# A change to a kernel

A Trainium2 kernel in raw Bass. Each change is traced through the code before it is run; then its result is given, and at the end why.

## The inputs

From the reference program:

~~~python
D_MODEL = 1024
BATCH = 1
SEQ = 512
DEPTH = 2
N_MIXERS = 2
N_GLA = (DEPTH + 1) // 2
N_POOL = DEPTH // 2
EPS = 1e-6
D_FF = 2816
GLA_HEADS = 4
GLA_KD = D_MODEL // 2
GLA_VD = D_MODEL
GLA_DK = GLA_KD // GLA_HEADS
GLA_DV = GLA_VD // GLA_HEADS
GATE_RANK = 16
GATE_TAU = 16.0
CHUNK = 64
POOL_WINDOWS = (2, 4, 8, 16)
POOL_GROUPS = len(POOL_WINDOWS)
POOL_GC = D_MODEL // POOL_GROUPS
MEM_LEN = 256
X_HEADS = 4
X_DH = D_MODEL // X_HEADS
kernel_name = "hybrid_gla_pool_macaron_memxattn"
_drawn_inputs = setup_inputs
def setup_inputs(seed: int = 0) -> dict:
    key = jax.random.key(seed)
    ks = iter(jax.random.split(key, 40))
    def nrm(shape, fan_in):
        return jax.random.normal(next(ks), shape, jnp.float32) * (fan_in ** -0.5)
    def gain(shape):
        return 1.0 + 0.02 * jax.random.normal(next(ks), shape, jnp.float32)
    def small(shape):
        return 0.01 * jax.random.normal(next(ks), shape, jnp.float32)
    D = D_MODEL
    return {
        "x": jax.random.normal(next(ks), (BATCH, SEQ, D), jnp.float32),
        "mem": jax.random.normal(next(ks), (BATCH, MEM_LEN, D), jnp.float32),
        "n_ffn1": gain((DEPTH, D)),
        "ffn1_w_gu": nrm((DEPTH, D, 2 * D_FF), D),
        "ffn1_w_down": nrm((DEPTH, D_FF, D), D_FF),
        "n_mix": gain((DEPTH, D)),
        "gla_w_in": nrm((N_GLA, D, 2 * GLA_KD + 2 * GLA_VD), D),
        "gla_w_g1": nrm((N_GLA, D, GATE_RANK), D),
        "gla_w_g2": nrm((N_GLA, GATE_RANK, GLA_KD), GATE_RANK),
        "gla_b_g": small((N_GLA, GLA_KD)),
        "gla_onorm": gain((N_GLA, GLA_DV)),
        "gla_w_out": nrm((N_GLA, GLA_VD, D), GLA_VD),
        "pool_w": nrm((N_POOL, POOL_GROUPS, POOL_GC, POOL_GC), POOL_GC),
        "pool_b": small((N_POOL, POOL_GROUPS, POOL_GC)),
        "pool_scale": gain((N_POOL, D)),
        "n_xattn": gain((DEPTH, D)),
        "n_mem": gain((DEPTH, D)),
        "x_w_q": nrm((DEPTH, D, D), D),
        "x_w_kv": nrm((DEPTH, D, 2 * D), D),
        "x_w_o": nrm((DEPTH, D, D), D),
        "n_ffn2": gain((DEPTH, D)),
        "ffn2_w_gu": nrm((DEPTH, D, 2 * D_FF), D),
        "ffn2_w_down": nrm((DEPTH, D_FF, D), D_FF),
        "n_final": gain((D,)),
    }
def setup_inputs(seed=0):
    import zlib
    import numpy as np
    out = dict(_drawn_inputs(seed))
    spreads = {}
    factors = {'n_ffn1': 4.032,
     'gla_b_g': 8.0,
     'gla_onorm': 5.109,
     'pool_b': 8.0,
     'pool_scale': 19.359,
     'n_xattn': 8.0,
     'n_mem': 8.0,
     'n_ffn2': 6.351,
     'n_final': 8.442}
    for name, (base, spread) in spreads.items():
        noise = np.random.default_rng([zlib.crc32(name.encode()), seed]).standard_normal(out[name].shape)
        drawn = base * np.exp(spread * noise) if base else spread * noise
        out[name] = __import__('jax').numpy.asarray(drawn.astype(out[name].dtype))
    for name, factor in factors.items():
        out[name] = (out[name] * factor).astype(out[name].dtype)
    return out
~~~

## The kernel

This version passes the check below. Parts that the changes do not touch are left out, as marked.

~~~python
from collections import namedtuple
from contextlib import ExitStack
import concourse.bass as bass
from concourse import mybir
F32 = mybir.dt.float32
F32R = mybir.dt.float32r
I32 = mybir.dt.int32
ALU = mybir.AluOpType
ACT = mybir.ActivationFunctionType
AX_X = mybir.AxisListType.X
P = 128
KB = 1024
def trunk(nc, io, out):
    _, SEQ, D = io.x.shape
    MEM = io.mem.shape[1]
    D_FF = io.ffn1_w_down.shape[1]
    T = SEQ // P
    C = D // P
    FC = D_FF // P
    HEADS = 4
# ... lines 21 to 25 left out
    DH = D // HEADS
    MT = MEM // P
# ... lines 28 to 34 stand in the diff
    HALF = FC // 2
    HALF_GROUPS = ((0, 6), (6, 5))
    KH, TH = C // 2, SEQ // 2
    PLAIN_FIRST = (4, 2, 2, 2)
    PRODUCTS = 7
    P1, P5, P6, P4, P2, P7, P3 = range(PRODUCTS)
# ... lines 41 to 46 left out
    DOWN_ORDER = (P1, P2, P5, P6, P3, P7, P4)
    DOWN_GROUPS = ((0, 4), (4, 4), (8, 3))
    DOWN_TILES = ((0, 2), (2, 2), (4, 2), (6, 2), (8, 2), (10, 1))
    PER = len(DOWN_TILES)
    LAST_TILE = PER * PRODUCTS
# ... lines 52 to 55 left out
    at, slot_end, slot_rows, area, loaded, mixed_slots, mixed_first = {}, [], [], [], [], [], {}
# ... lines 57 to 59 left out
    def place(name, parts, outs, rows=0, mixed=False, loads=1):
        at[name] = Place(len(slot_end), placed["parts"], placed["outs"])
# ... lines 62 to 72 left out
    def seven(n):
        return RUNS[n] == 1
# ... lines 75 to 79 left out
        for part in range(RUNS[n]):
# ... lines 81 to 100 left out
        for pair in range(4):
# ... lines 102 to 115 left out
        for pair in range(4):
# ... lines 117 to 130 left out
        for pair in range(4):
# ... lines 132 to 137 left out
        for pair in range(2):
# ... lines 139 to 152 left out
    def mixed_end(n, part):
        return mixed_first[n, part] + mixed_count(n, part)
# ... lines 155 to 163 left out
        return sum(not seven(i) for i in range(n))
    def tile(i, q):
        return PER * DOWN_ORDER.index(i) + q
# ... lines 167 to 170 left out
    def down_part(n):
        return PARTS if n == 3 else at["tile", n, 0].part
# ... lines 173 to 181 left out
    TRANSFERS = transfers_before(len(mixed_slots))
    H_BASE = {0: 0, 1: 8, 2: 16, 3: 24, 4: 32, 6: 40, 7: 48}
    ctx = ExitStack()
    with ctx:
        def sb(name, shape, dt=F32):
            return ctx.enter_context(nc.sbuf_tensor(name, shape, dt))
        def sem(name):
            return ctx.enter_context(nc.semaphore(name))
# ... lines 190 to 198 stand in the diff
        TURNED = (0, 2)
        o_scratch = nc.dram_tensor("o_scratch", [len(TURNED), T, DV, P], F32).ap()
# ... lines 201 to 205 left out
        raw = sb("raw", [P, 2, C, COLS])
        w_hi, w_lo = sb("w_hi", [P, 2, C, COLS], F32R), sb("w_lo", [P, 2, C, COLS], F32R)
        rms = sb("rms", [P, SEQ])
# ... lines 209 to 211 left out
        with nc.sbuf_tensor("acc_parts", [P, 2, SEQ], F32R) as acc_parts:
# ... lines 213 to 239 left out
        def region(name, offset, shape, dt=F32):
            with ExitStack() as e:
                if offset:
                    e.enter_context(nc.sbuf_tensor(f"below_{name}", [P, offset // 4], F32))
                return e.enter_context(nc.sbuf_tensor(name, shape, dt))
# ... lines 245 to 249 left out
        s_hi, s_lo = region("s_hi", 0, [P, 4, KH, TH], F32R), region("s_lo", 16 * KB, [P, 4, KH, TH], F32R)
# ... lines 251 to 254 left out
        half_hi, half_lo = region("half_hi", 44 * KB, [P, HALF, SEQ], F32R), region("half_lo", 66 * KB, [P, HALF, SEQ], F32R)
# ... lines 256 to 260 left out
        S = region("S", 52 * KB, [P, 2, DV])
# ... lines 262 to 294 left out
        def p_all_stored(n):
            by_act = sum(which in STORED_BY_ACT for which in BY_BLOCKS[:n + 1])
            if BY_BLOCKS[n] in STORED_BY_ACT:
# ... lines 298 to 304 stand in the diff
        def p_raw(h):
            return p_tok[:, h, :, :].rearrange("p t m -> p (t m)").rearrange("p (a s) -> p a s", a=MT)
        up = region("up", 0, [P, 4, PAD + SEQ])
# ... lines 308 to 313 left out
        band = region("band", 88 * KB, [P, 2, 2, BAND])
# ... lines 315 to 320 stand in the diff
        w_rest = region("w_rest", 32 * KB, [P, 3, SEQ])
        final_gain = region("final_gain", 38 * KB, [P, D])
        mid = region("mid", 44 * KB, [P, FC, SEQ])
        first_hi_forms = region("first_hi_forms", 88 * KB, [P, 4, TH], F32R)
        first_lo_forms = region("first_lo_forms", 92 * KB, [P, 4, TH], F32R)
# ... lines 326 to 328 left out
        ps = ctx.enter_context(nc.psum_tensor("ps", [P, 8, 512], F32))
# ... lines 330 to 350 left out
        sig = namedtuple("Semaphores", names)(*[sem(name) for name in names.split()])
        raw_loaded = [sem("raw_loaded_even"), sem("raw_loaded_odd")]
# ... lines 353 to 356 left out
        OPENED = 16
        T1_OPENED, T3_OPENED = 16 * len(rows), 112
        OUTER_LOADED = 16 * transfers_before(len(mixed_slots))
        FORM_SUMS = OPENED + 16 * len(FEEDS)
        TOKEN_SQUARES = ((0, 0), (0, 1), (1, 0), (1, 1), (1, 2), (1, 3), (0, 2), (0, 3))
        U4_SEEDED, C11_TAKEN, C22_READY, C12_TAKEN, C21_TAKEN, GATED = range(6)
# ... lines 363 to 370 stand in the diff
                return (sig.x_in_act if m % 2 else sig.x_in_dve), m // 2 + 1
            if f in AFTER_SEVEN:
# ... lines 373 to 427 left out
        def product_count(m, i):
            if i == P4 and first_of_run(m) or m == len(mixed_slots):
                return OPENED + PRODUCTS * m
# ... lines 431 to 444 stand in the diff
        RAW_AT = {(P1, 0): 0, (P1, 1): 1, (P2, 0): 2, (P2, 1): 3, (P3, 0): 4, (P3, 1): 5}
# ... lines 446 to 456 stand in the diff
            return x_scaled_odd if f in AFTER_SEVEN and kk % 2 else x_scaled
# ... lines 458 to 482 left out
        def down_form_source(n, k):
            i, q = DOWN_ORDER[k // PER], k % PER
            k0, nrows = DOWN_TILES[q]
            first = k0 + (HALF if i in (P2, P4, P3) else 0)
            return mid[:, first:first + nrows, row_tokens(n, i in (P4, P5, P6))]
# ... lines 488 to 506 left out
        def _(sp):
# ... lines 508 to 562 left out
            def load_ffn(n):
# ... lines 564 to 573 left out
                for part in range(RUNS[n]):
                    for s in run_slots(n, part):
# ... lines 576 to 578 left out
                        if w in mixed_slots and by_transfer(mixed_slots.index(w)):
# ... lines 580 to 582 left out
                              .then_inc(raw_loaded[w % 2], 16)
# ... lines 584 to 590 stand in the diff
# ... lines 591 to 643 left out
        def _(pool):
# ... lines 645 to 677 left out
            def store_x(m):
                pool.wait_ge(sig.x_blocks_ready, m - 3)
                to = x_scratch.rearrange("(b i) f -> i b f", i=32)
                for a in range(4):
                    f0 = m * P + 32 * a
                    pool.dma_start(to[:, :, f0:f0 + 32],
# ... lines 684 to 690 stand in the diff
            def add_squares(f, ms=None):
                for m in ms or range(C):
                    pool.wait_ge(sig.sq_ready, C * (f - 1) + m + 1)
                    if m == 0:
                        if f > 1:
                            pool.wait_ge(sig.norm_summed, f - 1)
                        if f == 2:
                            pool.wait_ge(sig.at_lo_ready, HEADS)
                        nc.gpsimd.tensor_copy(acc[:], sq[:, 0, :]).then_inc(sig.sq_added, 1)
                    else:
                        pool.wait_ge(sig.sq_added, C * (f - 1) + m)
                        nc.gpsimd.tensor_tensor(acc[:], acc[:], sq[:, m % 2, :], ALU.add).then_inc(sig.sq_added, 1)
# ... lines 703 to 714 left out
            def turn_x():
                to = x_scratch.rearrange("(b i) f -> i b f", i=32)
                for m in range(C):
# ... lines 718 to 720 left out
                    for a in range(4):
                        f0 = m * P + 32 * a
                        pool.dma_start(to[:, :, f0:f0 + 32],
                                       x_blocks[32 * a:32 * (a + 1), m % 4, :].rearrange("i (b j) -> i b j", j=32))\
                            .then_inc((sig.x_stored_even, sig.x_stored_odd)[m // 2 % 2], 16)
                for l in range(C + 2, mixed_count(3, 0)):
# ... lines 727 to 734 stand in the diff
                            .then_inc(sig.x_turned, 16)
# ... lines 736 to 749 left out
            def memory_store():
                columns_of = mem_scratch.rearrange("(b i) t -> i b t", i=32)
                for mt in range(MT):
                    pool.wait_ge(sig.blocks_ready, mt + 1)
                    for a in range(4):
                        tokens_of = slice(mt * P + 32 * a, mt * P + 32 * (a + 1))
                        pool.dma_start(columns_of[:, :, tokens_of],
                                       mem_blocks[32 * a:32 * (a + 1), mt, :].rearrange("i (b j) -> i b j", j=32))\
                            .then_inc(sig.mem_stored, 16)
# ... lines 759 to 768 left out
            def add_run(n, part):
                for l in range(2, mixed_count(n, part)):
                    add_outer(n, part, l)
# ... lines 772 to 812 left out
# ... lines 813 to 823 stand in the diff
# ... lines 824 to 827 left out
            pool.dma_start(rms_scratch.rearrange("t p -> (t p)").unsqueeze(0), rms[0:1, :]).then_inc(sig.tok_loaded, 16)
# ... lines 829 to 834 stand in the diff
            pool.wait_ge(sig.mem_stored, MT * 4 * 16)
            pool.wait_ge(sig.qin_ready, HEADS)
            pool.wait_ge(sig.decay_ready, HEADS)
# ... lines 838 to 865 left out
        def _(pe):
# ... lines 867 to 925 left out
            def norm(f):
# ... lines 927 to 937 left out
                last.then_inc(sig.norm_summed, 1)
            def down_ready(n, k):
                i, last_slot = DOWN_ORDER[k // PER], mixed_end(n, 0) - 1
                pe.wait_ge(sig.form_lo_ready, FORMS_DONE[n] + k + 1)
# ... lines 942 to 947 stand in the diff
                        pe.wait_ge(sig.mixed_dve_step, dve_step(last_slot, C21_TAKEN))
                    if i in (P6, P3, P7):
                        pe.wait_ge(sig.evacuated, evacuated_after(n, {P6: P1, P3: P5, P7: P6}[i]))
# ... lines 951 to 954 left out
            def down_by_token():
                for k, js in [(k, range(2)) for k in range(BY_BLOCK)] + [(k, (j,)) for j in range(2)
                                                                         for k in range(BY_BLOCK, LAST_TILE)]:
# ... lines 958 to 964 stand in the diff
                        for n in range(nrows):
                            last = down_three(to, (left_hi[:, n, ts], left_lo[:, n, ts]), (hi[:, n, :], lo[:, n, :]),
                                              i in (P1, P2, P5, P4) and (q, n) == (0, 0), (q, n) == (PER - 1, nrows - 1))
                        last.then_inc(sig.part_done, 1)
            def down_by_column(n):
                for k in range(LAST_TILE):
# ... lines 971 to 977 stand in the diff
                        for r in range(nrows):
                            last = down_three(to, (hi[:, r, cs], lo[:, r, cs]), (right_hi[:, r, :], right_lo[:, r, :]),
# ... lines 980 to 1067 left out
            def mixed_slot(n, part, l, j=None):
# ... lines 1069 to 1080 left out
                if m > 0:
# ... lines 1082 to 1089 stand in the diff
                block_product(n, m, P6, b)
# ... lines 1091 to 1400 left out
        def _(act):
            def hi_part(out_ap, in_ap, **kw):
                return nc.scalar.activation(out_ap, in_ap, ACT.Copy, **kw)
# ... lines 1404 to 1426 left out
            def scale_x(f, kk):
                n = KH * FEEDS.index(f) + kk
                act.wait_ge(*x_final(f, kk))
                if f in AFTER_SEVEN:
                    act.wait_ge(sig.form_lo_ready, FORMS_DONE[AFTER_SEVEN[f]] + tile(P7, PER))
                    if kk >= 2:
                        act.wait_ge(sig.x_sum_step, OPENED + 4 * (n - kk) + 3 * (kk - 1))
                elif kk > 0:
                    act.wait_ge(sig.x_sum_step, OPENED + 4 * n)
                elif n > 0:
                    act.wait_ge(sig.form_lo_ready, form_count(mixed_first[n // KH, 0], P4))
                hi_part(x_scaled_of(f, kk)[:], x[:, kk, :], scale=gain(f, kk)).then_inc(sig.x_scaled_ready, 1)
# ... lines 1439 to 1540 left out
            def opening():
# ... lines 1542 to 1547 left out
                for c in range(2):
                    act.wait_ge(sig.evacuated, at["gu", 0, 0].out + c + 1)
# ... lines 1550 to 1558 stand in the diff
                x_sums_hi(0, 3)
                split_next(at["gu", 0, 2].slot)
            def ffn(n, between=None):
# ... lines 1562 to 1569 left out
                for part in range(RUNS[n]):
# ... lines 1571 to 1577 left out
                    for pair in range(C // 2):
                        split_next(at["down", n, part, pair, 0].slot)
                        w = at["down", n, part, pair, 1].slot
                        if part == 1:
                            feed(f, 2 * pair)
                            feed(f, 2 * pair + 1)
# ... lines 1584 to 1593 stand in the diff
                i, q = DOWN_ORDER[k // PER], k % PER
                g, last_slot = q // 2, mixed_end(n, 0) - 1
# ... lines 1596 to 1612 left out
            def down_form_hi(n, k):
# ... lines 1614 to 1618 left out
                elif i in (P5, P4):
                    act.wait_ge(sig.mixed_dve_step, dve_step(last_slot, GATED))
# ... lines 1621 to 1633 stand in the diff
# ... lines 1634 to 1637 left out
# ... lines 1638 to 1648 stand in the diff
# ... lines 1649 to 1661 left out
            def feed_after_products(n):
# ... lines 1663 to 1666 left out
# ... lines 1667 to 1682 stand in the diff
# ... lines 1683 to 1697 left out
# ... lines 1698 to 1704 stand in the diff
# ... lines 1705 to 1716 left out
            def sums_hi(f):
                if f == SUM_FEEDS[0]:
                    hi_part(mean_r[:], mean_d[:])
                act.wait_ge(sig.sq_added, C * f)
                hi_part(acc_hi, acc[:]).then_inc(sig.acc_hi_ready, 1)
            def norm_roots(f):
                if f in SUM_FEEDS:
                    sums_hi(f)
                norm_root(f)
# ... lines 1726 to 1818 left out
            def memory_scale():
                act.wait_ge(sig.mem_loaded, 16)
                for mt in range(MT):
                    nc.scalar.activation(mem_blocks[:, mt, :], mem_tok[:, mt, :], ACT.Square,
                                         scale=float(D) ** -0.5, accum_out=mem_rms[:, mt:mt + 1])\
                      .then_inc(sig.mem_squared, 1)
                act.wait_ge(sig.mem_squared, MT)
                nc.scalar.activation(mem_rms[:], mem_rms[:], ACT.Sqrt, bias=eps[:]).then_inc(sig.mem_root, 1)
                act.wait_ge(sig.mem_rms_ready, 1)
                for mt in range(MT):
                    nc.scalar.activation(mem_tok[:, mt, :], mem_tok[:, mt, :], ACT.Copy,
                                         scale=mem_rms[:, mt:mt + 1]).then_inc(sig.mem_scaled, 1)
# ... lines 1831 to 1853 left out
            def band_split():
# ... lines 1855 to 1857 left out
# ... lines 1858 to 1864 stand in the diff
# ... lines 1865 to 1965 left out
            def gates_split():
                act.wait_ge(gates_loaded, 112)
                hi_part(g1_hi, g1[:].unsqueeze(2).broadcast_to([P, C, 3, RANK])).then_inc(sig.g_hi_ready, 1)
                hi_part(g2_all[:], g2[:]).then_inc(sig.g_hi_ready, 1)
# ... lines 1970 to 1994 left out
            scale_x(0, 0)
# ... lines 1996 to 2002 stand in the diff
# ... lines 2003 to 2093 left out
        def _(dve):
            def lo_part(out_ap, value, hi):
                return nc.vector.tensor_tensor(out_ap, value, hi.bitcast(F32), ALU.subtract)
# ... lines 2097 to 2159 left out
            def sum_x_first(f, kk):
                done = OPENED + 4 * KH * FEEDS.index(f) + 3 * kk
                low, high, sums, scaled = slice(0, TH), slice(TH, SEQ), x_sums_early[:, kk], x_scaled_of(f, kk)
                dve.wait_ge(sig.x_scaled_ready, OPENED + KH * FEEDS.index(f) + kk + 1)
                nc.vector.scalar_tensor_tensor(sums[:, 0, :], x[:, kk + KH, high], gain(f, kk + KH), scaled[:, high],
                                               ALU.mult, ALU.subtract).then_inc(sig.x_sum_step, 1)
                nc.vector.tensor_tensor(sums[:, 2, :], scaled[:, low], scaled[:, high], ALU.subtract)\
                  .then_inc(sig.x_sum_step, 1)
                dve.wait_ge(sig.x_sum_step, done + 1)
                nc.vector.scalar_tensor_tensor(sums[:, 1, :], sums[:, 0, :], -1.0, scaled[:, low],
                                               ALU.mult, ALU.subtract).then_inc(sig.x_sum_step, 1)
# ... lines 2171 to 2281 left out
                    nc.vector.tensor_tensor(t[:, s % 2, :], ps[:, at["gu", n, s].out % 4, :], rms[:], ALU.mult)\
# ... lines 2283 to 2378 left out
            def opening():
# ... lines 2380 to 2384 left out
                for c in range(2):
                    dve.wait_ge(sig.part_done, p0 + c + 1)
                    nc.vector.tensor_tensor(t[:, c, :], ps[:, (o0 + c) % 4, :], rms[:], ALU.mult)\
                      .then_inc(sig.evacuated, 1)
                sum_x(0, 1)
# ... lines 2390 to 2402 stand in the diff
                sum_columns(0)
# ... lines 2404 to 2407 left out
            def ffn(n, between=None):
# ... lines 2409 to 2416 left out
                for part in range(RUNS[n]):
# ... lines 2418 to 2420 left out
                    def residual(m):
# ... lines 2422 to 2427 left out
                        if part == 1:
# ... lines 2429 to 2436 stand in the diff
                    if seven(n):
                        down_products(n)
                        continue
                    for pair in range(C // 2):
# ... lines 2441 to 2446 left out
                        for m in (2 * pair, 2 * pair + 1):
                            residual(m)
                            if part == 1:
# ... lines 2450 to 2460 stand in the diff
                            band_split()
            def part(name, c):
                dve.wait_ge(sig.part_done, at[name].part + c + 1)
# ... lines 2464 to 2469 left out
            def sums_lo(f):
                dve.wait_ge(sig.acc_hi_ready, SUM_FEEDS.index(f) + 1)
                lo_part(acc_lo, acc[:], acc_hi).then_inc(sig.acc_lo_ready, 1)
            def norm_inverses(f):
                if f in SUM_FEEDS:
                    sums_lo(f)
                norm_inverse(f)
# ... lines 2477 to 2494 left out
            def spread_rms(f):
                dve.wait_ge(sig.rms_spread, SPREAD_FEEDS.index(f) + 1)
                nc.vector.tensor_copy(rms[:], ps[:, 4, :]).then_inc(sig.norm_ready, 1)
                dve.wait_ge(sig.norm_ready, RMS_FEEDS.index(f) + 1)
# ... lines 2499 to 2505 stand in the diff
                lo_part(down_w(n, w_lo, k), down_source(n, k), down_w(n, w_hi, k)).then_inc(sig.w_lo_ready, 1)
            def down_form_lo(n, k):
                i, q = DOWN_ORDER[k // PER], k % PER
                row_sums, before = ROW_SUMS[n]
# ... lines 2510 to 2516 stand in the diff
                ks, first, second = slice(k0, k0 + nrows), row_tokens(n, False), row_tokens(n, True)
                dve.wait_ge(sig.form_lo_ready, FORMS_DONE[n] + tile(P5, q) + 1)
                nc.vector.tensor_tensor(mid[:, ks, second], mid[:, ks, second], mid[:, ks, first], ALU.subtract)\
                  .then_inc(ROW_SUMS[n][0], 1)
# ... lines 2521 to 2577 left out
            def down_products(n):
                if n == 3:
                    nc.vector.tensor_scalar_mul(rms_neg[:], rms_tok[:], -0.5).then_inc(sig.tok_ready, 1)
                    dve.wait_ge(sig.tok_ready, len(TOK_FEEDS) + 1)
# ... lines 2582 to 2588 stand in the diff
                        down_lo(n, k)
# ... lines 2590 to 2596 left out
                        third_form(n, k - tile(P3, 1))
# ... lines 2598 to 2604 stand in the diff
                        early_gained(0)
# ... lines 2606 to 2617 left out
            def feed_after_products(n):
# ... lines 2619 to 2635 stand in the diff
                    sum_x_last(f, kk)
# ... lines 2637 to 2640 left out
                sum_four(first)
# ... lines 2642 to 2649 stand in the diff
                nc.vector.tensor_tensor(acc[:], acc[:], square_of(f, m), ALU.add).then_inc(sig.sq_added, 1)
# ... lines 2651 to 2719 left out
            def entering_q(h):
# ... lines 2721 to 2723 left out
# ... lines 2724 to 2729 stand in the diff
                        dve.wait_ge(sig.s_lo_ready, 3 * h + max(n - 1, 0))
# ... lines 2731 to 2768 left out
            def o_turned(h):
                dve.wait_ge(sig.evacuated, at[f"c{h}"].out + 2)
# ... lines 2771 to 2777 stand in the diff
                    bank = 6 + c if h == 1 else None if h in TURNED else part(f"t{h}", c)
# ... lines 2779 to 2797 left out
            def memory_scale():
                dve.wait_ge(sig.mem_root, 1)
                nc.vector.reciprocal(mem_rms[:], mem_rms[:]).then_inc(sig.mem_rms_ready, 1)
            def memory_blocks():
                for mt in range(MT):
                    dve.wait_ge(sig.mem_scaled, mt + 1)
                    nc.vector.transpose(mem_blocks[:, mt, :], mem_tok[:, mt, :]).then_inc(sig.blocks_ready, 1)
# ... lines 2805 to 2960 left out
            def pooled_lo(g):
# ... lines 2962 to 2964 left out
                lo_part(p_lo[:, gs, :], means[g][:, :, PAD:], p_hi[:, gs, :]).then_inc(sig.p_lo_ready, 1)
            def band_split():
# ... lines 2967 to 2973 stand in the diff
# ... lines 2974 to 3014 left out
            lo_part(w_lo[:, 1, C // 2:, :], raw[:, 1, C // 2:, :], w_hi[:, 1, C // 2:, :]).then_inc(sig.w_lo_ready, 1)
            nc.vector.tensor_copy(x[:, C - 2, :], ps[:, IN_BANK[C - 2], :]).then_inc(sig.x_in_dve, 1)
            dve.wait_ge(sig.x_in_act, 4)
# ... lines 3018 to 3025 stand in the diff
            dve.wait_ge(sig.gt_hi_ready, 1)
            lo_part(gt_all[GR:2 * GR, :], gt[GR:2 * GR, :], gt_all[GR:2 * GR, :]).then_inc(sig.gt_lo_ready, 1)
# ... lines 3028 to 3147 left out
def kernel(**inputs):
# ... lines 3149 to 3153 left out
    for name, value in inputs.items():
        array = np.ascontiguousarray(value)
        arrays[f"in_{name}"] = array
        io[name] = nc.dram_tensor(f"in_{name}", array.shape, mybir.dt.from_np(array.dtype), kind="ExternalInput").ap()
# ... lines 3158 to 3162 left out
~~~

## The check

Each version is built for the chip and then run in the instruction-level simulator with its race detector on. The run must end, and the outputs must be finite and agree with the reference within bounds. A version can fail by a data race, a semaphore race, a deadlock, NaN or inf, wrong values, a read of memory that it has not written, or a refusal by the build. The simulator fills memory that was never written with NaN and refuses most reads of bytes that still belong to an earlier tile. The race detector takes semaphore waits and drains, with what follows from them, as order. Queue order serves between TensorE's matmuls and transposes, except in the row-tile case below; on another engine it does not order a compute instruction's write after an earlier compute instruction's read, whatever the distance. It also counts as data races, when nothing orders them, two engines on one PSUM bank and 32-partition quadrant, reads included; two matmuls from different row tiles of one tiling mode into one bank and quadrant; and two Pool instructions in which different Q7 cores both read or both write the same 16 partitions, the cores being counted from each operand's start partition. A wait on an engine's compute instruction covers its earlier compute instructions. Most reads of SBUF or PSUM bytes last written under another tensor's name are refused, padding included.

## Change 1, to the kernel above

~~~diff
--- before.py
+++ after.py
@@ -28,7 +28,7 @@
     EPS = 1e-6
     WINDOWS = (2, 4, 8, 16)
     PAD = WINDOWS[-1]
-    RUNS = (2, 1, 2, 1)
+    RUNS = (1, 1, 2, 1)
     COLS = 256
     assert (SEQ, D, DK, DV, MT, FC) == (512, 1024, P, 2 * P, 2, 22)
     FEEDS = (0, 3, 4, 7)
@@ -190,9 +190,8 @@
         x = sb("x", [P, C, SEQ])
         with ExitStack() as early:
             xg_blocks = early.enter_context(nc.sbuf_tensor("xg_blocks", [P, C // 2, SEQ], F32))
-            mem_tok = early.enter_context(nc.sbuf_tensor("mem_tok", [P, MT, D], F32))
+            early.enter_context(nc.sbuf_tensor("between_blocks", [P, MT, D], F32))
             x_turned = early.enter_context(nc.sbuf_tensor("x_turned", [P, T, SEQ], F32))
-            mem_blocks = early.enter_context(nc.sbuf_tensor("mem_blocks", [P, MT, D], F32))
         with ExitStack() as last_run:
             w_chain = last_run.enter_context(nc.sbuf_tensor("w_chain", [P, HALF, SEQ], F32))
         h_hi, h_lo = sb("h_hi", [P, C, SEQ], F32R), sb("h_lo", [P, C, SEQ], F32R)
@@ -298,7 +297,7 @@
                 return sig.p_stored_by_act, 64 * by_act
             return sig.p_stored, 64 * (len(TURNED) + n + 1 - by_act)
         def p_all_loaded(n):
-            return (sig.p_loaded_even, sig.p_loaded_odd)[n % 2], 32 * (n // 2 + 1) + 16 * (n >= HEADS)
+            return (sig.p_loaded_even, sig.p_loaded_odd)[n % 2], 32 * (n // 2 + 1) + 16 * (1 + (n >= HEADS))
         p_blocks = sq[:].rearrange("p a n -> p (a n)")
         def p_columns(n):
             return p_scratch[n].rearrange("t (b i) s -> i (t b) s", i=32)
@@ -315,6 +314,7 @@
         first_hi = region("first_hi", 90 * KB + 512, [P, 2, SEQ], F32R)
         later_hi = region("later_hi", 94 * KB + 512, [P, 2, BAND], F32R)
         first_lo = region("first_lo", 95 * KB + 768, [P, 2, PAD], F32R)
+        mem_tok, mem_blocks = region("mem_tok", 44 * KB, [P, MT, D]), region("mem_blocks", 52 * KB, [P, MT, D])
         x_scaled_odd = region("x_scaled_odd", 48 * KB, [P, SEQ])
         x_sums_early = region("x_sums_early", 50 * KB, [P, KH, 4, TH])
         x_blocks = region("x_blocks", 88 * KB, [P, 4, SEQ])
@@ -363,8 +363,8 @@
         SEEDED, P5_TAKEN, LOW_SILU = 1, 2, 3
         block = ctx.enter_context(nc.Block())
         FEED_AFTER = (1, 4, 5)
-        X_COUNTED = (1, 5, 6)
-        AFTER_SEVEN = {4: 1}
+        X_COUNTED = (5, 6)
+        AFTER_SEVEN = {1: 0, 4: 1}
         X_OUT = {2: ("OUT", 1, 0), 3: ("xo", 0, 0), 7: ("xo", 1, 0)}
         def x_final(f, m):
             if f == 0:
@@ -431,14 +431,17 @@
             return OPENED + PRODUCTS * m + i + int(first_of_run(m) and i < P4)
         FORMS_DONE = {n: form_count(mixed_end(n, 0), P4) for n in range(4) if seven(n)}
         PRODUCTS_DONE = {n: OPENED + PRODUCTS * mixed_end(n, 0) for n in FORMS_DONE}
-        CHAIN_ADDED = {1: ((sig.mem_stored, 64 * MT), (sig.tok_loaded, 32), (sig.gain_loaded, 0)),
-                       3: ((sig.t1_added, T1_OPENED + 16 * TRANSFERS), (sig.p_loaded_even, 112), (sig.p_loaded_odd, 112))}
-        T3_ADDED = {1: ((sig.o_loaded, 64), (sig.p_loaded_even, 64), (sig.p_loaded_odd, 64)),
-                    3: ((sig.t3_added, T3_OPENED + 16 * TRANSFERS), (sig.o_loaded, 80), (sig.x_turned, 80))}
-        REST_LOADED = {1: (sig.gt_lo_ready, 1), 3: (sig.x_sums_ready, OPENED + KH * len(FEEDS))}
-        CHAIN_LOADED = {1: ((sig.gate_neg, 2), (sig.gate_log, 2), (sig.gate_ln, 2)),
+        CHAIN_ADDED = {0: ((sig.x_stored_even, 0), (sig.x_stored_odd, 0), (sig.x_turned, 0)),
+                       1: ((sig.mem_stored, 64 * MT), (sig.tok_loaded, 32), (sig.gain_loaded, 0)),
+                       3: ((sig.t1_added, T1_OPENED + 16 * TRANSFERS), (sig.p_loaded_even, 128), (sig.p_loaded_odd, 128))}
+        T3_ADDED = {0: ((sig.o_loaded, 0), (sig.p_loaded_even, 0), (sig.p_loaded_odd, 0)),
+                    1: ((sig.o_loaded, 80), (sig.p_loaded_even, 80), (sig.p_loaded_odd, 80)),
+                    3: ((sig.t3_added, T3_OPENED + 16 * TRANSFERS), (sig.o_loaded, 96), (sig.x_turned, 48 + 80))}
+        REST_LOADED = {0: (sig.mask_ready, 1), 1: (sig.gt_lo_ready, 1), 3: (sig.x_sums_ready, OPENED + KH * len(FEEDS))}
+        CHAIN_LOADED = {0: ((sig.x_in_dve, 4), (sig.identity_ready, 1), (sig.consts_ready, 4)),
+                        1: ((sig.gate_neg, 2), (sig.gate_log, 2), (sig.gate_ln, 2)),
                         3: ((sig.x_in_act, 4), (sig.first_w_hi, PIECES), (sig.t1_loaded, OPENED + 16 * TRANSFERS))}
-        ROW_SUMS = {1: (sig.z_biased, HEADS), 3: (sig.x_sum_step, FORM_SUMS)}
+        ROW_SUMS = {0: (sig.first_cols_done, 1), 1: (sig.z_biased, HEADS), 3: (sig.x_sum_step, FORM_SUMS)}
         def down_bank(n, i, j):
             first = 0 if n == 3 else down_out(n, 0) % 4
             return {P1: 4, P6: 4, P7: 4, P2: 6, P5: first, P3: first, P4: 2 - first}[i] + j
@@ -446,11 +449,13 @@
         def down_w(n, parts, k):
             spot = (2 * down_area(n) + k) % 4
             return wide(parts[:, spot // 2])[:, 2 * (spot % 2):2 * (spot % 2) + DOWN_TILES[k % PER][1], :]
-        def down_forms(first, parts, k):
-            nrows, at_k = DOWN_TILES[k % PER][1], 2 * ((k - 2) % 2)
-            if k < 2:
+        def extra_forms(n):
+            return 2 if n > 0 else 0
+        def down_forms(n, first, parts, k):
+            nrows, at_k = DOWN_TILES[k % PER][1], 2 * (k % 2)
+            if k < extra_forms(n):
                 return first[:, 2 * k:2 * k + nrows, :]
-            return parts[:, (k - 2) % 8 // 2, at_k:at_k + nrows, :]
+            return parts[:, (k - extra_forms(n)) % 8 // 2, at_k:at_k + nrows, :]
         def square_of(f, m):
             return (t if f in AFTER_SEVEN and m % 4 >= 2 else sq)[:, m % 2, :]
         def x_scaled_of(f, kk):
@@ -584,7 +589,7 @@
                             sp.dma_start(raw[:, w % 2, KH:, P:], both[:, KH:, 1, s * P:(s + 1) * P])\
                               .then_inc(raw_loaded[w % 2], 16)
                             continue
-                        if s < 2 and n > 0 and seven(n - 1):
+                        if s < 2 and n > 0 and AFTER_SEVEN.get(FEEDS[n]) == n - 1:
                             sp.wait_ge(sig.w_lo_ready, first_tile(n - 1) + tile(P7, 2 * s + 1) + 1)
                         else:
                             sp.wait_ge(sig.w_lo_ready, w - 1)
@@ -684,7 +689,7 @@
                                    xg_blocks[32 * a:32 * (a + 1), m - 4, :].rearrange("i (b j) -> i b j", j=32))\
                         .then_inc((sig.x_stored_even, sig.x_stored_odd)[m // 2 % 2], 16)
             def load_x_turned(g, done):
-                pool.wait_ge((sig.x_stored_even, sig.x_stored_odd)[g], 2 * 4 * 16)
+                pool.wait_ge((sig.x_stored_even, sig.x_stored_odd)[g], 48 + 2 * 4 * 16)
                 fs, of = (slice((2 * n + g) * 2 * P, (2 * n + g + 1) * 2 * P) for n in (0, 1))
                 pool.dma_start(x_turned[:, :, fs], x_scratch.rearrange("(t p) f -> p t f", p=P)[:, :, of])\
                     .then_inc(done, 16)
@@ -727,8 +732,8 @@
                     add_outer(3, 0, l)
                     if l in X_BACK:
                         half, pair = divmod(X_BACK.index(l), 2)
-                        pool.wait_ge(sig.x_stored_even, (C + 4) * 2 * 16)
-                        pool.wait_ge(sig.x_stored_odd, (C + 4) * 2 * 16)
+                        pool.wait_ge(sig.x_stored_even, 48 + (C + 4) * 2 * 16)
+                        pool.wait_ge(sig.x_stored_odd, 48 + (C + 4) * 2 * 16)
                         hs, tokens_of = slice(half * SEQ, (half + 1) * SEQ), slice(2 * pair, 2 * pair + 2)
                         pool.dma_start(x_by_token[:, tokens_of, hs],
                                        x_scratch.rearrange("(t p) f -> p t f", p=P)[:, tokens_of, hs])\
@@ -813,11 +818,9 @@
             for part in range(6):
                 pool.dma_start(g2[part * RANK:(part + 1) * RANK, :], io.gla_w_g2[0]).then_inc(gates_loaded, 16)
             add_run(0, 0)
-            add_run(0, 1)
-            pool.wait_ge(sig.product_done, OPENED + PRODUCTS * mixed_end(0, 1))
+            add_down_sums(0)
+            pool.wait_ge(sig.form_lo_ready, FORMS_DONE[0] + tile(P7, PER))
             pool.dma_start(mem_tok[:], io.mem[0].rearrange("(t p) d -> p t d", p=P)).then_inc(sig.mem_loaded, 16)
-            memory_store()
-            add_squares(1)
             pool.wait_ge(sig.norm_summed, 1)
             nc.gpsimd.memset(scan_mask[:], 1.0).then_inc(sig.scanmask_ready, 1)
             pool.wait_ge(sig.scanmask_ready, 1)
@@ -829,6 +832,7 @@
             pool.wait_ge(sig.tok_loaded, 16)
             pool.dma_start(rms_tok[:], rms_scratch.rearrange("t p -> p t"), allow_slow_non_contiguous=True)\
                 .then_inc(sig.tok_loaded, 16)
+            memory_store()
             store_o(0)
             load_o(0)
             store_o(2)
@@ -942,6 +946,8 @@
                 pe.wait_ge(sig.w_lo_ready, first_tile(n) + k + 1)
                 if k % PER == 0:
                     if i == P2:
+                        if n == 0:
+                            pe.wait_ge(sig.cols_ready, 2)
                         pe.wait_ge(sig.mixed_dve_step, dve_step(last_slot, C11_TAKEN))
                         pe.wait_ge(sig.mixed_act_step, act_step(last_slot, P5_TAKEN))
                     if i in (P5, P4):
@@ -958,7 +964,7 @@
                     i, q = DOWN_ORDER[k // PER], k % PER
                     down_ready(3, k)
                     hi, lo = down_w(3, w_hi, k), down_w(3, w_lo, k)
-                    left_hi, left_lo = down_forms(first_hi_forms, s_hi, k), down_forms(first_lo_forms, s_lo, k)
+                    left_hi, left_lo = down_forms(3, first_hi_forms, s_hi, k), down_forms(3, first_lo_forms, s_lo, k)
                     nrows = DOWN_TILES[q][1]
                     for j in js:
                         to, ts = ps[:, down_bank(3, i, j), :], slice(j * P, (j + 1) * P)
@@ -971,7 +977,7 @@
                     i, q = DOWN_ORDER[k // PER], k % PER
                     down_ready(n, k)
                     hi, lo = down_w(n, w_hi, k), down_w(n, w_lo, k)
-                    right_hi, right_lo = down_forms(first_hi_forms, s_hi, k), down_forms(first_lo_forms, s_lo, k)
+                    right_hi, right_lo = down_forms(n, first_hi_forms, s_hi, k), down_forms(n, first_lo_forms, s_lo, k)
                     nrows = DOWN_TILES[q][1]
                     for c in range(C // 2):
                         to, cs = ps[:, down_bank(n, i, c // 2), c % 2 * TH:(c % 2 + 1) * TH], slice(c * P, (c + 1) * P)
@@ -1082,8 +1088,6 @@
                     pe.wait_ge(sig.mixed_act_step, count(3, act_step(m - 1, P5_TAKEN)))
                 if (part, l) == (0, 0):
                     pe.wait_ge(sig.x_sums_ready, OPENED + KH * (n + 1))
-                if (n, part, l) == (0, 1, 0):
-                    pe.wait_ge(sig.cols_ready, 2)
                 block_product(n, m, P5, 7)
                 form_ready(P6)
                 pe.wait_ge(sig.mixed_act_step, count(3, act_step(m, SEEDED)))
@@ -1550,9 +1554,6 @@
                     nc.scalar.activation(t[:, c, :], t[:, c, :], ACT.Silu).then_inc(sig.silu_done, 1)
                 x_sums_hi(0, 1)
                 scale_x(0, 2)
-                for c in range(2):
-                    act.wait_ge(sig.evacuated, at["gu", 0, 1].out + c + 1)
-                    hi_part(half_hi[:, c, :], t[:, c, :]).then_inc(sig.mid_hi_ready, 1)
                 split_next(at["gu", 0, 1].slot)
                 x_sums_hi(0, 2)
                 scale_x(0, 3)
@@ -1584,10 +1585,6 @@
                             split_next(w)
                         elif pair < 3:
                             split_next(w)
-                        if (n, part, pair) == (0, 0, 1):
-                            gates_split()
-                        if (n, part, pair) == (0, 1, 0):
-                            memory_scale()
                         if (n, part, pair) == (2, 1, 1):
                             band_split()
             def down_hi(n, k):
@@ -1621,13 +1618,14 @@
                     act.wait_ge(row_sums, before + HALF)
                 else:
                     act.wait_ge(row_sums, before + HALF + PER * (P6, P3, P7).index(i) + q + 1)
-                if k < 2 and n == 3:
-                    act.wait_ge(sig.x_turned, 16 + 64)
-                elif 2 <= k < 10:
-                    act.wait_ge(sig.product_done, product_count(last_slot, (P5, P6, P7, P3)[(k - 2) // 2]))
-                elif k >= 10:
-                    act.wait_ge(sig.part_done, down_part(n) + 2 * (k - 7))
-                hi_part(down_forms(first_hi_forms, s_hi, k), down_form_source(n, k)).then_inc(sig.form_hi_ready, 1)
+                in_ring = k - extra_forms(n)
+                if in_ring < 0 and n == 3:
+                    act.wait_ge(sig.x_turned, 48 + 16 + 64)
+                elif 0 <= in_ring < 8:
+                    act.wait_ge(sig.product_done, product_count(last_slot, (P5, P6, P7, P3)[in_ring // 2]))
+                elif in_ring >= 8:
+                    act.wait_ge(sig.part_done, down_part(n) + 2 * (k - 7 + 2 - extra_forms(n)))
+                hi_part(down_forms(n, first_hi_forms, s_hi, k), down_form_source(n, k)).then_inc(sig.form_hi_ready, 1)
             def down_products(n):
                 down_hi(n, 3)
                 for k in range(LAST_TILE):
@@ -1638,11 +1636,14 @@
                     if k + 4 < LAST_TILE:
                         down_form_hi(n, k + 4)
                     if n < 3:
+                        if k == 4 and n == 0:
+                            gates_split()
                         if k == 12:
                             nc.scalar.activation(idle[:], eps[:], ACT.Sqrt)
                         if k == LAST_TILE - 2:
-                            scale_x(FEED_AFTER[n], 0)
-                            scale_x(FEED_AFTER[n], 1)
+                            if n == 1:
+                                scale_x(FEED_AFTER[n], 0)
+                                scale_x(FEED_AFTER[n], 1)
                             feed_square(FEED_AFTER[n], 0)
                         continue
                     if k == 18:
@@ -1667,16 +1668,24 @@
                 for m in range(KH):
                     act.wait_ge(*x_final(f, m))
                     feed_hi(f, m)
-                scale_x(f, 2)
+                if n == 1:
+                    scale_x(f, 2)
                 split_hi(w % 2, area[w], loaded[w], slot_end[w - 3], C)
-                scale_x(f, 3)
+                if n == 1:
+                    scale_x(f, 3)
                 for m in range(KH, C):
                     act.wait_ge(*x_final(f, m))
                     feed_hi(f, m)
                 for m in range(KH, C):
                     feed_square(f, m)
+                if n == 0:
+                    sums_hi(f)
                 split_hi((w + 1) % 2, area[w + 1], loaded[w + 1], slot_end[w - 1], C)
+                if n == 0:
+                    memory_scale()
                 norm_root(f)
+                if n == 0:
+                    return
                 for kk in range(KH):
                     x_sums_hi(f, kk)
             def token_out(tt):
@@ -1698,7 +1707,8 @@
             def feed_square(f, m):
                 act.wait_ge(*x_final(f, m))
                 if f in AFTER_SEVEN:
-                    act.wait_ge(sig.sq_added, C * (f - 1) + max(m - 3, 0))
+                    if C * (f - 1) + m > 3:
+                        act.wait_ge(sig.sq_added, C * (f - 1) + max(m - 3, 0))
                 elif C * (f - 1) + m >= 2:
                     act.wait_ge(sig.sq_added, C * (f - 1) + m - 1)
                 nc.scalar.activation(square_of(f, m), x[:, m, :], ACT.Square).then_inc(sig.sq_ready, 1)
@@ -1858,7 +1868,7 @@
                 hi_part(first_hi[:, :, BAND:], band[:, :, 0, BAND - 1:BAND].broadcast_to([P, 2, SEQ - BAND]))\
                     .then_inc(sig.band_hi_ready, 1)
             def tokens(g):
-                act.wait_ge((sig.x_turned, sig.gain_loaded)[g], 16 + 48 * g)
+                act.wait_ge((sig.x_turned, sig.gain_loaded)[g], 48 + 16)
                 act.wait_ge(sig.tok_ready, TOK_FEEDS.index(5) + 1)
                 for tt in range(T):
                     hi_part(xt_hi[:, g, tt, :], x_turned[:, tt, g * 2 * P:(g + 1) * 2 * P], scale=rms_tok[:, tt:tt + 1])\
@@ -1996,7 +2006,6 @@
             first_square(1)
             first_square(2)
             ffn(0)
-            norm_roots(1)
             split_next(at["Q0"].slot)
             act.wait_ge(sig.gt_ready, 1)
             hi_part(gt_all[:], gt[:]).then_inc(sig.gt_hi_ready, 1)
@@ -2390,13 +2399,13 @@
                 for c in range(2):
                     dve.wait_ge(sig.part_done, p0 + c + 3)
                     dve.wait_ge(sig.silu_done, c + 1)
-                    nc.vector.tensor_tensor(t[:, c, :], t[:, c, :], ps[:, (o0 + 2 + c) % 4, :], ALU.mult)\
+                    nc.vector.tensor_tensor(mid[:, c, :], t[:, c, :], ps[:, (o0 + 2 + c) % 4, :], ALU.mult)\
                       .then_inc(sig.evacuated, 1)
                 x_sums_lo(0, 1)
                 sum_x(0, 2)
                 for c in range(2):
-                    dve.wait_ge(sig.mid_hi_ready, c + 1)
-                    lo_part(half_lo[:, c, :], t[:, c, :], half_hi[:, c, :]).then_inc(sig.mid_ready, 1)
+                    dve.wait_ge(sig.evacuated, o0 + 2 + c + 1)
+                    nc.vector.tensor_tensor(mid[:, c, :], mid[:, c, :], rms[:], ALU.mult).then_inc(sig.mid_ready, 1)
                 split_next(at["gu", 0, 1].slot)
                 x_sums_lo(0, 2)
                 sum_x(0, 3)
@@ -2429,8 +2438,6 @@
                             dve.wait_ge(sig.x_half_ready, OPENED + C * split_runs_before(n) + m + 1)
                         nc.vector.tensor_tensor(x[:, m, :], x[:, m, :], t[:, c, :], ALU.add)\
                           .then_inc(sig.x_ready if part == 1 else sig.x_half_ready, 1)
-                        if (n, part, m) == (0, 1, C // 2):
-                            dve.wait_ge(sig.mem_stored, MT * 4 * 16)
                         if (n, part) == (2, 1) and m >= 4:
                             dve.wait_ge(*x_final(5, m))
                             nc.vector.transpose(xg_blocks[:, m - 4, :], x[:, m, :]).then_inc(sig.x_blocks_ready, 1)
@@ -2450,11 +2457,6 @@
                                 feed(f, m)
                         if part == 1 or pair < 3:
                             split_next(w)
-                        if (n, part, pair) == (0, 0, 1):
-                            all_columns()
-                        if (n, part, pair) == (0, 1, 0):
-                            memory_scale()
-                            memory_blocks()
                         if (n, part, pair) == (2, 0, 1):
                             window_counts()
                         if (n, part, pair) == (2, 1, 1):
@@ -2499,7 +2501,7 @@
             def turn_block(m):
                 dve.wait_ge(*x_final(7, m))
                 if m >= 4:
-                    dve.wait_ge((sig.x_stored_even, sig.x_stored_odd)[m // 2 % 2], 2 * 2 * 4 * 16)
+                    dve.wait_ge((sig.x_stored_even, sig.x_stored_odd)[m // 2 % 2], 48 + 2 * 2 * 4 * 16)
                 nc.vector.transpose(x_blocks[:, m % 4, :], x[:, m, :]).then_inc(sig.x_blocks_ready, 1)
             def down_lo(n, k):
                 dve.wait_ge(sig.w_hi_ready, first_tile(n) + k + 1)
@@ -2510,7 +2512,7 @@
                 dve.wait_ge(sig.form_hi_ready, FORMS_DONE[n] + k + 1)
                 if i in (P5, P6, P3, P7):
                     dve.wait_ge(row_sums, before + HALF + (0 if i == P5 else PER * (P6, P3, P7).index(i) + q + 1))
-                lo_part(down_forms(first_lo_forms, s_lo, k), down_form_source(n, k), down_forms(first_hi_forms, s_hi, k))\
+                lo_part(down_forms(n, first_lo_forms, s_lo, k), down_form_source(n, k), down_forms(n, first_hi_forms, s_hi, k))\
                     .then_inc(sig.form_lo_ready, 1)
             def second_form(n, q):
                 k0, nrows = DOWN_TILES[q]
@@ -2582,7 +2584,7 @@
                     nc.vector.tensor_scalar_mul(rms_tok[:], rms_tok[:], 0.5).then_inc(sig.tok_ready, 1)
                 down_lo(n, 3)
                 if n == 3:
-                    dve.wait_ge(sig.x_turned, 16 + 64)
+                    dve.wait_ge(sig.x_turned, 48 + 16 + 64)
                     dve.wait_ge(sig.tok_ready, len(TOK_FEEDS) + 2)
                 for k in range(LAST_TILE):
                     if k >= 4:
@@ -2598,7 +2600,9 @@
                     if k % PER == 3 and k > PER:
                         take_product(n, DOWN_ORDER[k // PER - 1])
                     if n < 3:
-                        if k >= LAST_TILE - 2:
+                        if k == 4 and n == 0:
+                            all_columns()
+                        if k >= LAST_TILE - 2 and n == 1:
                             sum_x_first(FEED_AFTER[n], k - (LAST_TILE - 2))
                         continue
                     if k == 19:
@@ -2619,17 +2623,25 @@
                 f, w = FEED_AFTER[n], first_tile(n) + LAST_TILE
                 for m in range(KH):
                     feed(f, m)
-                sum_x_first(f, 2)
+                if n == 1:
+                    sum_x_first(f, 2)
                 add_square(f, 1)
                 add_square(f, 2)
                 split_lo(w % 2, area[w], w + 1, C)
                 take_product(n, P4)
-                sum_x_first(f, 3)
+                if n == 1:
+                    sum_x_first(f, 3)
                 for m in range(KH, C):
                     feed(f, m)
                 for m in range(3, C):
                     add_square(f, m)
+                if n == 0:
+                    sums_lo(f)
                 split_lo((w + 1) % 2, area[w + 1], w + 2, C)
+                if n == 0:
+                    memory_scale()
+                    norm_inverse(f)
+                    return
                 first = mixed_slots.index(w + 2)
                 sum_columns(first)
                 for kk in range(KH):
@@ -2642,8 +2654,9 @@
             def add_square(f, m):
                 dve.wait_ge(sig.sq_ready, C * (f - 1) + m + 1)
                 if m == 1:
-                    dve.wait_ge(sig.norm_summed, f - 1)
-                    dve.wait_ge(sig.sq_added, C * (f - 1))
+                    if f > 1:
+                        dve.wait_ge(sig.norm_summed, f - 1)
+                        dve.wait_ge(sig.sq_added, C * (f - 1))
                     nc.vector.tensor_tensor(acc[:], square_of(f, 0), square_of(f, 1), ALU.add).then_inc(sig.sq_added, 2)
                     return
                 dve.wait_ge(sig.sq_added, C * (f - 1) + m)
@@ -2724,6 +2737,8 @@
                 lo_part(qin_lo[:], e[:, 1, :], qin_hi[:]).then_inc(sig.qin_lo_ready, 1)
             def states(h):
                 dve.wait_ge(sig.decay_ready, h + 1)
+                if h == 0:
+                    dve.wait_ge(sig.mem_stored, MT * 4 * 16)
                 for n in range(T - 1):
                     update = ps[:, 6 + n // 2, (n % 2) * DV:(n % 2 + 1) * DV]
                     if n >= 2 or (h > 0 and n == 0):
@@ -2771,7 +2786,7 @@
                 nc.vector.transpose(p_blocks, o_tok[:].rearrange("p t d -> p (t d)")).then_inc(sig.o_blocks_ready, 1)
             def gated(h):
                 if h in TURNED:
-                    dve.wait_ge(sig.o_loaded, 32 * (TURNED.index(h) + 1))
+                    dve.wait_ge(sig.o_loaded, 16 + 32 * (TURNED.index(h) + 1))
                 else:
                     dve.wait_ge(sig.part_done, at[f"t{h}"].part + 2)
                 for c in range(2):
@@ -2967,7 +2982,7 @@
                 dve.wait_ge(sig.band_hi_ready, 2)
                 lo_part(first_lo[:], band[:, :, 0, 0:PAD], first_hi[:, :, 0:PAD]).then_inc(sig.band_lo_ready, 1)
             def tokens(g):
-                dve.wait_ge((sig.x_turned, sig.gain_loaded)[g], 16 + 48 * g)
+                dve.wait_ge((sig.x_turned, sig.gain_loaded)[g], 48 + 16)
                 for tt in range(T):
                     dve.wait_ge(sig.xt_hi_ready, T * g + tt + 1)
                     scaled_lo_part(xt_lo[:, g, tt, :], x_turned[:, tt, g * 2 * P:(g + 1) * 2 * P],
@@ -3018,8 +3033,8 @@
             dve.wait_ge(sig.x_in_dve, 4)
             sum_x(0, 0)
             ffn(0)
-            norm_inverses(1)
             query_key("Q0", q, float(DK) ** -0.5)
+            memory_blocks()
             dve.wait_ge(sig.g1_done, 1)
             nc.vector.tensor_tensor(gt[:], ps[0:3 * GR, 6, :], rms[0:3 * GR, :], ALU.mult).then_inc(sig.gt_ready, 1)
             dve.wait_ge(sig.gt_ready, 1)
~~~

### Trace

1. Inventory, in diff order.
- `RUNS` becomes (1,1,2,1), so ffn 0 takes the seven-product down path.
- `mem_tok` and `mem_blocks` leave the early area for 44 KB and 52 KB; a filler keeps the layout.
- `p_all_loaded` gains 16.
- `AFTER_SEVEN` gains 1:0; `X_COUNTED` loses 1.
- The chain, T3, rest and row-sum tables gain entry 0 on borrowed semaphores; later bases move.
- `extra_forms(n)` is 0 for n = 0; `down_forms` takes n.
- The SP wait for `s < 2` is keyed on `AFTER_SEVEN`.
- Waits on `x_stored_*` and `x_turned` gain 48.
- Pool: `add_down_sums(0)`, a late `mem_tok` load, a late `memory_store`, no `add_squares(1)`.
- PE: the `cols_ready` wait moves to P2 of ffn 0.
- ACT: opening half split removed; `gates_split`, `memory_scale`, `sums_hi` moved; form waits rewritten.
- DVE: opening writes `mid`; `all_columns`, `memory_scale`, `memory_blocks`, `sums_lo` moved; `states(0)` waits on `mem_stored`.

2. Semaphore bases. In the old version `gain_loaded` starts its chain use at 0 and `tokens(1)` waits for 64, one 16 being the load itself. So a chain run adds 48 to each of its three semaphores. For entry 0 these are `x_stored_even`, `x_stored_odd` and `x_turned`, each from 0 to 48. Stores m = 4..7 add 128 per parity: `load_x_turned` waits 48+128. `turn_block(4)` needs m = 0,1 stored, 48+256. `turn_x` ends at 48+384, and (C+4)*32 = 384. All three agree. A T3 run adds 16 each: `o_loaded` 64→80 and 80→96, `p_loaded` 64→80 and 112→128, `gated` 16+32. `p_all_loaded` adds 16, then 32 from n = HEADS. `x_turned` for n = 3 is 48+80. These close.

3. Can the borrowed load semaphores be met early? `x_in_dve` has base 4, and `x_final(0,m)` reaches m//2+1 = 4, so 4 is its final own count; DVE waits for 4 before ffn(0). `identity_ready`, `consts_ready` 4, `mask_ready` 1 and `first_cols_done` 1 have their own increments in lines left out. No printed line contradicts the bases.

4. Form ring. For n = 0, k = 0..7 map to `parts[:, k//2, 2*(k%2)]`, each released by products (P5,P6,P7,P3)[k//2] of the last mixed slot. That is the old mapping shifted by two. At k = 8 the entry of tile 0 is reused. One finished tile would give `part_done` 2, while the code waits for 2*(8-7+2) = 6, three tiles. Is that short? No, it is stricter by two. For n = 1 the expression is still 2*(k-7), so k = 10 waits 6, tiles 0..2, and reuses tile 2.

5. Can the stricter wait lock? ACT reaches form 8 in iteration 4, after `down_hi` up to 4 and forms up to 7. PE tile 2 needs only form 2 and weight tile 2. At k = 20 the wait covers tile 14; at k = 41 tile 35, whose forms are long issued. No cycle. Forms 2 and 3 now wait for P6 of the last slot instead of P5, and P6 needs ACT's `SEEDED`. Where ACT issues its first four forms lies in lines left out, so that corner is not decided by print.

6. `cols_ready`. P1 writes banks 4,5; P2 is the first to write 6 and 7 (`down_bank` gives 6+j), at k = 6. DVE runs `all_columns` at its k == 4, before PE's wait matters. Does DVE need a form beyond reach? Form 8 needs tile 2 only, and tiles 0..5 do not wait on `cols_ready`. The PE instructions that fill the column banks are left out; they must precede tile 6. ACT's `gates_split` waits for `gates_loaded` 112 = 7*16, whose loads Pool issues before `add_run(0, 0)`. It closes as far as printed.

7. `mem_tok` over `mid`. `mid` starts at 44 KB with 2 KB chunks; `mem_tok` covers chunks 0..3 and `mem_blocks` 4..7. P7 has order index 5, so `tile(P7, PER)` = 36. Only P4 remains, reading `k0 + HALF`, chunks 11..21. Form lo number 36 follows its form hi, and the wait covers earlier DVE work, so chunks 0..7 are finished. ACT's Square into `mem_blocks` waits `mem_loaded` 16, behind that Pool wait. `x_scaled_odd` (48 KB) and `x_sums_early` (50 KB) would collide, but `scale_x` and `sum_x_first` run only `if n == 1`. Closed.

8. Lifetime of the new areas. ACT squares, DVE takes the reciprocal, ACT scales, DVE transposes after `mem_scaled`, Pool stores after `blocks_ready`. All bytes are written under the same names before reading. `S` is at 52 KB, inside `mem_blocks`; `states(0)` now waits `mem_stored` 128 = 2*4*16. The order is right. Other GLA regions between 44 and 60 KB have offsets in lines left out. Does Pool's move lock? `memory_store` follows `norm_summed` 1 and the rms stores, while DVE issues `memory_blocks` straight after `query_key("Q0")`, before `states`. The printed waits form no cycle.

9. Squares of feed 1. DVE's m == 1 raises `sq_added` by 2, then m = 2..7 bring it to 8. ACT m = 4 waits 1, which means 2, after sq[:,0] is consumed. m = 5 waits 2, m = 6 waits 3 for t[:,0], m = 7 waits 4. `sums_hi` waits 8. Pool's `add_squares(2)` starts after `norm_summed` 1, so `acc` is ordered. The guard `> 3` drops only waits for 0.

10. ACT against DVE in the tail. ACT: feeds, `split_hi(w)`, squares, `sums_hi`, `split_hi(w+1)`, `memory_scale`, `norm_root`. DVE: adds, `split_lo(w)`, feeds, adds 3..7, `sums_lo`, `split_lo(w+1)`, `memory_scale`, `norm_inverse`. ACT's wait on `mem_rms_ready` is met by a DVE instruction whose only inputs are earlier ACT work. `norm_roots(1)` and `norm_inverses(1)` are removed, so nothing doubles.

11. Weight slots. The ffn 0 tail was 16 down slots and is now 42 tiles, a shift of 26, even, so the `w % 2` parity of later slots holds. For n = 1, `AFTER_SEVEN.get(3)` is None against 0, so SP takes `w - 1`, right because attention slots lie between. For n = 2, 1 == 1 keeps the tile wait.

12. Opening. DVE writes `mid[:, c, :]` at evacuations o0+3 and o0+4, waits for the same count, then multiplies by `rms` in place and raises `mid_ready`. On DVE, the removed ACT split had only `half_lo` as reader, also removed. Is `rms` applied twice? Where the seven path scales its products is left out. Operands are SBUF or one PSUM input, legal on VectorE.

13. Weighing. No printed line gives a fault. The riskiest new access is the `mem_tok` load over `mid`, closed by `form_lo_ready` at tile 36, with `S` over `mem_blocks` closed by the `mem_stored` wait. Left undecided are GLA offsets near 44 to 60 KB, ACT's first forms and the `rms` factor. The forecast is a pass; a deadlock or race through an unprinted line would be next.

Verdict before the run: it passes the check (chance of passing: 66 in 100).

### Result

The version passed the check. It also gave the right result on a Trainium2 chip.

## Why change 1 passed

A near version failed with a data race:

~~~text
RaceCondition: Single-core race (core 0)
WRITE(raw) without proper synchronization with prior op WRITE(raw) that updates raw_loaded_even to 672, but this WRITE only waited on raw_loaded_even >= 656. Both are SDMA packets (numbered per (queue, engine) ring, over the whole run, in the order their producers registered them): prior is packets on HWDGE queue of SP (qSPDynamicHW) engines 0,1,2,3,4,5,6,7,8,9,10,11,12,13,14,15 (#130 on engine 0); current is packets on HWDGE queue of SP (qSPDynamicHW) engines 0,1,2,3,4,5,6,7,8,9,10,11,12,13,14,15 (#132 on engine 0): same ring (engine 0), but no packet from #130 up to (not including) #132 carr [cut]
[cut]
~~~

From that version to this one:

~~~diff
--- before.py
+++ after.py
@@ -590,5 +590,5 @@
                               .then_inc(raw_loaded[w % 2], 16)
                             continue
-                        if s < 2 and n > 0 and seven(n - 1):
+                        if s < 2 and n > 0 and AFTER_SEVEN.get(FEEDS[n]) == n - 1:
                             sp.wait_ge(sig.w_lo_ready, first_tile(n - 1) + tile(P7, 2 * s + 1) + 1)
                         else:
~~~

It holds because each load into `raw` still waits until that half has been split. The place where it could most easily have broken is the SP wait for the first two slots of ffn 1.

`RUNS[0]` is now 1, so `seven(0)` is true. The near version's `seven(n - 1)` therefore gave n = 1 the tile wait: `first_tile(0)` + 32 for s = 0 and + 34 for s = 1. `tile(P7, ...)` there is 31 and 33, while the 42 tiles run to 41 and the attention slots, such as `at["Q0"].slot`, follow. That count was reached long before slot w - 2 was split.

The passing line asks `AFTER_SEVEN.get(FEEDS[n]) == n - 1`. For n = 1, `FEEDS[1]` is 3 and has no entry, so SP waits for `w_lo_ready` at `w - 1`, which covers slot w - 2 in the same half. For n = 2, `FEEDS[2]` is 4 and maps to 1, so both versions agree; for n = 3 neither condition holds.

The message fits: two writes of `raw`, the earlier one raising `raw_loaded_even` to 672, with only 656 awaited, 42 transfers against 41. The pair is likely an ffn 1 load and the load two slots before; the message does not name the slots. The rule, that one ring does not order two DMA writes, comes from the message and from the Trainium skill's DMA page.

The trace in hindsight. Step 11 decided it: it computed `AFTER_SEVEN.get(3)` as None, took `w - 1`, and gave the attention slots as the reason. That is what the near version lacked.

Step 12's words that the removed split "had only `half_lo` as reader" leave out the PE reads of `half_hi`, which are not printed. Steps 3, 5, 6 and 8 also lean on left-out lines: the borrowed semaphores' increments, the first form order, the column banks and the GLA offsets.

The pass settles these doubts for the simulator: no lock, no race over `mem_tok` or `mem_blocks`, and the `rms` factor right. The chip run adds the right result.

To carry over. When a stage that used one weight path takes another, check each condition keyed on the path rather than on adjacency: a wait on a late tile protects a reused load buffer only if the next load follows those tiles directly.
